# A change to a kernel

A Trainium2 kernel in raw Bass. Each change is traced through the code before it is run; then its result is given, and at the end why.

## The inputs

From the reference program:

~~~python
D_MODEL = 1024
BATCH = 1
SEQ = 1024
DEPTH = 1
HEAD_DIM = 64
MIX_WIDTH = D_MODEL
RWKV_WIDTH = 3 * D_MODEL // 8
LRU_WIDTH = D_MODEL // 4
SBA_WIDTH = MIX_WIDTH - RWKV_WIDTH - LRU_WIDTH
RWKV_HEADS = RWKV_WIDTH // HEAD_DIM
LRU_BLOCKS = LRU_WIDTH // HEAD_DIM
SBA_HEADS = SBA_WIDTH // HEAD_DIM
DECAY_RANK = 64
ICLR_RANK = 64
GATE_RANK = 128
RWKV_GN_EPS = 64e-5
CONV_WIDTH = 4
LRU_C = 8.0
SBA_BLOCK = 128
RWKV_COLS = 3 * RWKV_WIDTH + DECAY_RANK + ICLR_RANK + GATE_RANK
LRU_COLS = 2 * LRU_WIDTH
SBA_COLS = 3 * SBA_WIDTH
IN_COLS = RWKV_COLS + LRU_COLS + SBA_COLS
N_EXPERTS = 16
N_GROUPS = 4
EXPERTS_PER_GROUP = N_EXPERTS // N_GROUPS
TOP_K = 2
D_EXPERT = 512
MOE_BLOCK = 256
ALPHA = (2.0 * DEPTH) ** 0.25
BETA = (8.0 * DEPTH) ** -0.25
LN_EPS = 1e-5
RMS_EPS = 1e-6
kernel_name = 'hymba_rwkv7_rglru_stickbreak_grouped_moe'
~~~

The reference program's inputs, by name, type and shape:

~~~text
x: float32 [1, 1024, 1024]
w_in: float32 [1, 1024, 3072]
shift_mu: float32 [1, 1408]
rwkv_w0: float32 [1, 384]
rwkv_w_up: float32 [1, 64, 384]
rwkv_a0: float32 [1, 384]
rwkv_a_up: float32 [1, 64, 384]
rwkv_g_up: float32 [1, 128, 384]
rwkv_k_k: float32 [1, 384]
rwkv_k_a: float32 [1, 384]
rwkv_r_k: float32 [1, 384]
rwkv_ln_g: float32 [1, 384]
rwkv_ln_b: float32 [1, 384]
lru_conv_w: float32 [1, 4, 256]
lru_conv_b: float32 [1, 256]
lru_wa: float32 [1, 4, 64, 64]
lru_ba: float32 [1, 256]
lru_wx: float32 [1, 4, 64, 64]
lru_bx: float32 [1, 256]
lru_lambda: float32 [1, 256]
lru_norm_g: float32 [1, 256]
sba_norm_g: float32 [1, 384]
w_out: float32 [1, 1024, 1024]
ln1_g: float32 [1, 1024]
ln1_b: float32 [1, 1024]
ln2_g: float32 [1, 1024]
ln2_b: float32 [1, 1024]
router_w: float32 [1024, 16]
router_b: float32 [16]
exp_w_gate: float32 [1, 16, 1024, 512]
exp_w_up: float32 [1, 16, 1024, 512]
exp_w_down: float32 [1, 16, 512, 1024]
~~~

## The kernel

This version passes the check below. Parts that the changes do not touch are left out, as marked.

~~~python
import math
from contextlib import ExitStack
import concourse.bass as bass
from concourse import mybir
F32 = mybir.dt.float32
BF16 = mybir.dt.bfloat16
I32 = mybir.dt.int32
U32 = mybir.dt.uint32
U8 = mybir.dt.uint8
ALU = mybir.AluOpType
ACT = mybir.ActivationFunctionType
AX = mybir.AxisListType
D = 1024
S = 1024
P = 128
# ... lines 16 to 19 left out
C = 64
NPAIR = RW_W // P
RW_T, LRU_T, SBA_T = 11, 4, 6
# ... lines 23 to 26 left out
HB = 512
# ... lines 28 to 32 left out
LEVELS = 6
# ... lines 34 to 37 left out
def wait(e, sem, v):
    if v > 0:
        e.wait_ge(sem, v)
def layer_kernel(nc, t, out):
    ctx = ExitStack()
    with ctx:
        def sb(name, shape, dt=F32):
            return ctx.enter_context(nc.sbuf_tensor(name, shape, dt))
        def sem(name):
            return ctx.enter_context(nc.semaphore(name))
# ... lines 48 to 53 left out
        lower = sb("lower", [P, LEVELS, P], U8)
        upper = sb("upper", [P, LEVELS, P], U8)
        restart = sb("restart", [P, S], BF16)
        vec = sb("vec", [P, 96])
        consts = sb("consts", [P, 8])
        w_up = sb("w_up", [P, RW_W])
        g_up = sb("g_up", [P, RW_W])
        lru_w = sb("lru_w", [P, 2, 2, HD])
        pc = sb("pc", [P, NPAIR, S // C])
        carry = sb("carry", [P, 2])
        RK = sb("RK", [P, RW_T + 6, S])
        RW = RK[:, 0:RW_T, :]
        KB = RK[:, RW_T:RW_T + 6, :]
        YT = sb("YT", [P, KT, S])
        SQ = sb("SQ", [P, 9, S])
        XS = sb("XS", [P, 12, S])
        TT = sb("TT", [P, 3, S])
        SV = SQ[:, 6:9, :].rearrange("p a b -> p (a b)").rearrange("p (n c) -> p n c", c=SBA_W)
        nvec = [0]
        def vcol(n):
            a = nvec[0]
            nvec[0] += n
            return a
        V_MU = vcol(RW_T)
        V_W0, V_A0, V_KK, V_KA, V_RK, V_LNG, V_LNB, V_SG = [vcol(3) for _ in range(8)]
        V_CW, V_CB, V_BA, V_BX, V_LAM, V_LG = vcol(8), vcol(2), vcol(2), vcol(2), vcol(2), vcol(2)
        V_L1G, V_L1B = vcol(KT), vcol(KT)
        V_LAST = nvec[0]
        V_NMU, V_NKA = vcol(RW_T), vcol(3)
        V_C, V_NC, V_L1 = vcol(2), vcol(2), vcol(2)
        assert nvec[0] <= 96
        def v1(i):
            return vec[:, i:i + 1]
        PS = [ctx.enter_context(nc.psum_tensor(f"PS{i}", [P, 2 * HB], F32)) for i in range(4)]
        s_const = sem("consts_loaded")
        s_derived = sem("derived_consts_dve")
        s_lamc = sem("lambda_steps_act")
        s_masks = sem("masks_built_pool")
        s_masksd = sem("masks_built_dve")
        s_x = [sem(f"x_loaded{i}") for i in range(NT)]
        s_w = [sem(f"w_in_loaded{i}") for i in range(4)]
        s_pp = sem("proj_in_psum")
        s_pa = sem("shift_kept_by_act")
        s_pd = sem("shift_done_by_dve")
        s_pe = sem("proj_copied_by_act")
        s_ld, s_la, s_lp = sem("lru_dve"), sem("lru_act"), sem("lru_pe")
        s_rd, s_ra, s_rp = sem("rwkv_dve"), sem("rwkv_act"), sem("rwkv_pe")
# ... lines 101 to 106 stand in the diff
        s_wo, s_rc, s_op = sem("w_out_loaded"), sem("router_consts_loaded"), sem("mixed_in_psum")
        s_xr = [sem(f"x_rows_loaded{i}") for i in range(6)]
        s_n1d, s_n1a = sem("norm1_dve"), sem("norm1_act")
        s_x1p, s_x1t, s_lg = sem("residual_transposed"), sem("residualT_copied"), sem("raw_logits_in_psum")
        s_rtw, s_csp, s_csd = sem("router_weights_scaled"), sem("router_sums_in_psum"), sem("router_consts_dve")
        s_lgt, s_lgd = sem("logit_shift"), sem("logits_done")
        s_rpool, s_q, s_qd, s_qa, s_qp = [sem(f"router_{x}") for x in ("pool", "chain", "dve", "act", "pe")]
        s_tab = sem("block_table_ready")
        s_gh, s_gp, s_gates = sem("gate_one_hots"), sem("gates_in_psum"), sem("block_gates_ready")
        s_acc, s_put, s_gc = sem("sums_initialized"), sem("scatter_tokens_picked"), sem("block_gate_picked")
        s_hot, s_idp, s_idx, s_x1d = [sem(x) for x in ("dispatch_one_hots", "tokens_in_psum", "block_tokens", "x1_stored")]
        s_pick = sem("block_tokens_picked")
        s_third = [sem(f"weight_thirds_loaded{k}") for k in range(5)]
        s_xg, s_xgp, s_ta, s_td = sem("block_rows"), sem("block_transposed"), sem("xgT_act"), sem("xgT_dve")
        s_g1, s_u1, s_si, s_hd = sem("gate_in_psum"), sem("up_in_psum"), sem("silu_done"), sem("hidden_done")
        s_htp, s_htd, s_y1 = sem("hidden_transposed"), sem("hiddenT_copied"), sem("down_in_psum")
        s_hd2, s_htp2, s_hta = sem("hidden_done_2"), sem("hidden_transposed_2"), sem("hiddenT_copied_2_act")
        s_ya, s_yd, s_ys = sem("y_act"), sem("y_dve"), sem("y_stored")
        s_gt = [sem(f"sums_loaded{i}") for i in range(NT)]
        s_tick = [sem("sp_passed_wait"), sem("pool_passed_wait")]
        s_l2, s_n2a, s_out, s_scaled = sem("norm2_consts"), sem("norm2_act"), sem("out_stored"), sem("x1_scaled")
        s_f1, s_f2, s_f3, s_f4 = [sem(f"norm2_{x}") for x in ("moments", "bias", "times_gain", "plus_bias")]
        s_init = sem("identities_set")
        s_tl, s_ul = sem("inverse_level"), sem("inverse_transposed_level")
        s_bz, s_bx, s_bv = sem("z_in_psum"), sem("attn_transposed"), sem("attn_v_in_psum")
        s_bc = sem("attn_carry_kept")
        s_bd, s_ba, s_bt, s_bo = sem("attn_dve"), sem("attn_act"), sem("attnT_copied"), sem("attn_out_copied")
        s_ns = sem("head_squares_act")
        s_na, s_np, s_nd = sem("head_norm_act"), sem("head_norm_pe"), sem("head_norm_dve")
        s_fm, s_fg, s_fq = [sem(f"rwkv_norm_{x}_in_psum") for x in ("means", "gates", "squares")]
        s_f1d, s_f2d, s_f3d, s_f4d = [sem(f"rwkv_norm_{x}") for x in ("centered", "scaled", "biased", "gated")]
        s_fa, s_fb, s_wo2 = sem("rwkv_norm_squared"), sem("rwkv_norm_root"), sem("w_out_late_loaded")
        const_loads = [(vec[:, 0:V_LAST], t["vecs"]), (w_up[:, :], t["lora_up"]), (g_up[:, :], t["g_up"]),
                       (lru_w[:, :, :, :], t["lru_w"])]
        CONSTS = 16 * len(const_loads)
        block = ctx.enter_context(nc.Block())
        def proj_sp(e):
            for ct in range(CT):
                if ct >= 4:
                    wait(e, s_pp, ct - 3)
                e.dma_start(XS[:, 8 + ct % 4, :], t["w_in"][ct]).then_inc(s_w[ct % 4], 16)
                if ct == 0:
                    for kt in range(KT):
                        e.dma_start(XS[:, kt, :], t["xT"][kt]).then_inc(s_x[kt], 16)
            for k in range(1, 4):
                wait(e, s_pp, CT - 4 + k)
                e.dma_start(XS[:, 8 + k, :], t["w_v"][:, (k - 1) * S:k * S]).then_inc(s_w[k], 16)
# ... lines 154 to 160 left out
        def proj_pe(e, n):
            proj_free(e, n)
            acc = PS[n % 2]
            if n < CT:
                wait(e, s_w[n % 4], 16 * (n // 4 + 1))
                for half in range(2):
                    for kt in range(KT):
                        if n == 0 and half == 0:
                            wait(e, s_x[kt], 16)
                        m = e.matmul(acc[:, half * HB:(half + 1) * HB], XS[:, 8 + n % 4, kt * P:(kt + 1) * P],
                                     XS[:, kt, half * HB:(half + 1) * HB], start=kt == 0, stop=kt == KT - 1)
            else:
# ... lines 173 to 177 left out
                for kt in range(KT):
                    m = e.matmul(acc[:, 0:SBA_W], XS[:, kt, i * P:(i + 1) * P], wv[:, kt, :],
                                 start=kt == 0, stop=kt == KT - 1)
            m.then_inc(s_pp, 1)
        def proj_act(e, n):
            wait(e, s_pp, n + 1)
            if n < LRU_T:
                e.copy(YT[:, 3 + n, :], PS[n % 2][:, :]).then_inc(s_pe, 1)
            elif n < RW_END:
                r = n - LRU_T
                wait(e, s_derived, 1)
                e.activation(RW[:, r, :], PS[n % 2][:, :], ACT.Identity, scale=v1(V_NMU + r)).then_inc(s_pa, 1)
            elif n < RW_END + NPAIR:
                e.mul(SQ[:, n - RW_END, :], PS[n % 2][:, :], HD ** -0.5).then_inc(s_pe, 1)
            elif n < CT:
                e.copy(SQ[:, n - RW_END, :], PS[n % 2][:, :]).then_inc(s_pe, 1)
            else:
                e.copy(SV[:, n - CT, :], PS[n % 2][:, 0:SBA_W]).then_inc(s_pe, 1)
        def proj_dve(e, r):
            wait(e, s_pa, r + 1)
            e.scalar_tensor_tensor(RW[:, r, 1:S], PS[(r + LRU_T) % 2][:, 0:S - 1], v1(V_MU + r), RW[:, r, 1:S],
# ... lines 199 to 202 left out
        def lru_bufs(u):
            return KB[:, 3 * u, :], KB[:, 3 * u + 1, :], KB[:, 3 * u + 2, :], TT[:, u, :], YT[:, 3 + u, :], YT[:, 5 + u, :]
        def lru_dve(e, u):
# ... lines 206 to 220 left out
            yield
# ... lines 222 to 232 left out
            yield
# ... lines 234 to 246 left out
            yield
# ... lines 248 to 291 left out
        def heads_sum(e, acc, src):
            for half in range(2):
                m = e.matmul(acc[:, half * HB:(half + 1) * HB], head_ones[:, :], src[:, half * HB:(half + 1) * HB],
                             start=True, stop=True)
            return m
        def lru_pe(e, u, part):
            A, B = lru_bufs(u)[0:2]
            if part < 2:
# ... lines 300 to 304 left out
                for half in range(2):
                    for b in range(2):
                        q = slice(b * HD, (b + 1) * HD)
# ... lines 308 to 314 left out
        def rw_bufs(g):
            T = [TT[:, i, :] for i in range(3)] if g != 1 else [YT[:, 5 + i, :] for i in range(3)]
            return T + [KB[:, g, :], KB[:, 3 + g, :], YT[:, g, :], RW[:, g, :], RW[:, 3 + g, :], RW[:, 6 + g, :]]
        def rw_pre_act(e):
            wait(e, s_pd, RW_T)
            e.activation(RW[0:HD, 9, :], RW[0:HD, 9, :], ACT.Tanh)
            e.activation(RW[:, 10, :], RW[:, 10, :], ACT.Sigmoid).then_inc(s_ra, 1)
# ... lines 322 to 398 left out
        def rw_pe(e, g, part):
            T1, T2, T3, K, B, Y, r, k, v = rw_bufs(g)
            a0, d0 = g * RA + 1, g * RD
            if part == 0:
# ... lines 403 to 407 left out
                for rows, acc in ((slice(0, HD), PS[2]), (slice(HD, P), PS[3])):
                    for half in range(2):
                        m = e.matmul(acc[:, half * HB:(half + 1) * HB], w_up[rows, g * P:(g + 1) * P],
                                     RW[rows, 9, half * HB:(half + 1) * HB], start=True, stop=True)
# ... lines 412 to 423 left out
        def masks_pool(e):
# ... lines 425 to 433 left out
            for dst, src in const_loads:
                e.dma_start(dst, src).then_inc(s_const, 16)
        def masks_dve(e):
# ... lines 437 to 443 left out
            for i, x in enumerate((1e-6, 8 * math.log(2.0), 64e-5, 1e-5)):
# ... lines 445 to 451 left out
            step(e.tensor_single_scalar(ip, ip, C - 1, ALU.bitwise_and))
            step(e.tensor_single_scalar(jf, jf, C - 1, ALU.bitwise_and))
            step(e.tensor_tensor(xr, ip, jf, ALU.bitwise_xor))
            step(e.tensor_copy(xrf, xr))
            step(e.tensor_tensor(dff, jf, ip, ALU.subtract))
            step(e.tensor_tensor(ident2[:, :], ident[:, 0:C], ident[:, C:P], ALU.add))
            step(e.tensor_single_scalar(m1, dff, 0.0, ALU.is_gt))
            step(e.tensor_single_scalar(m2, dff, 0.0, ALU.is_ge))
            for k in range(2):
                step(e.tensor_copy(mask4[:, 2 * k, :], m2[:, 0:C]))
                step(e.tensor_copy(mask4[:, 2 * k + 1, :], m1[:, 0:C]))
            step(e.tensor_single_scalar(m2, dff, 0.0, ALU.is_lt))
            for lv in range(LEVELS):
                step(e.tensor_single_scalar(dff, xrf, float(1 << lv), ALU.is_ge))
                step(e.scalar_tensor_tensor(dff, xrf, float(2 << lv), dff, ALU.is_lt, ALU.mult))
                step(e.tensor_tensor(upper[:, lv, :], dff, m1, ALU.mult))
                step(e.tensor_tensor(lower[:, lv, :], dff, m2, ALU.mult))
            wait(e, s_const, CONSTS)
            e.tensor_scalar(vec[:, V_NMU:V_NMU + RW_T], vec[:, V_MU:V_MU + RW_T], -1.0, 1.0, ALU.mult, ALU.add)\
                .then_inc(s_derived, 1)
            step(e.tensor_scalar(vec[:, V_NKA:V_NKA + 3], vec[:, V_KA:V_KA + 3], -1.0, 1.0, ALU.mult, ALU.add))
            step(e.tensor_scalar(vec[:, V_C:V_C + 2], vec[:, V_LAM:V_LAM + 2], -1.0, 0.0, ALU.mult, ALU.max))
            e.wait_ge(s_lamc, 3)
            step(e.tensor_tensor(vec[:, V_C:V_C + 2], vec[:, V_C:V_C + 2], vec[:, V_L1:V_L1 + 2], ALU.add))
            step(e.tensor_scalar_mul(vec[:, V_NC:V_NC + 2], vec[:, V_C:V_C + 2], -8.0))
            e.tensor_scalar_mul(vec[:, V_C:V_C + 2], vec[:, V_C:V_C + 2], 8.0).then_inc(s_masksd, 1)
        def lam_act(e):
            a = vec[:, V_L1:V_L1 + 2]
            wait(e, s_const, CONSTS)
            e.activation(a, vec[:, V_LAM:V_LAM + 2], ACT.Abs).then_inc(s_lamc, 1)
            e.wait_ge(s_lamc, 1)
            e.activation(a, a, ACT.Exp, scale=-1.0).then_inc(s_lamc, 1)
            e.wait_ge(s_lamc, 2)
            e.activation(a, a, ACT.Ln, bias=1.0).then_inc(s_lamc, 1)
        NTL, NUL, NM1 = LEVELS - 1, LEVELS, LEVELS - 1
        XF = XS[:, :, :].rearrange("p a b -> p (a b)")
        off = [0]
        def lay(n):
            a = off[0]
            off[0] += n
            return XF[:, a:a + n]
        NH = 2 * NPAIR
        KZ, KK, KV, KBC, KKC, KA = 0, 1, 2, 3, 4, 5
        BUF = lay(NPAIR * 9 * P).rearrange("p (g k c) -> p g k c", g=NPAIR, k=9)
        T_, U_, M1 = [lay(NH * C) for _ in range(3)]
        WY = lay(NH * P)
# ... lines 498 to 503 stand in the diff
        ATb = [lay(S) for _ in range(2)]
        assert off[0] <= 12 * S
        def RB(j):
            return PS[2 + j // 2][:, (j % 2) * HB:(j % 2 + 1) * HB]
        pairs3 = lambda x: x.rearrange("p (g c) -> p g c", g=NPAIR)
        GC = NPAIR * C
        DIAG = [slice(0, C), slice(C, P)]
        HEADS = [(g, hh, DIAG[hh], 2 * g + hh) for g in range(NPAIR) for hh in range(2)]
        def block64(x, r, n):
            return x[r, n * C:(n + 1) * C]
        def tile_of(b):
            return slice(b * P, (b + 1) * P), [slice(b * P + c * C, b * P + (c + 1) * C) for c in range(2)]
        def mats_pool(e):
            for b in range(NB):
                tk, _ = tile_of(b)
                wait(e, s_rd, RD * NPAIR)
                if b == 0:
                    wait(e, s_pp, CT + NT)
# ... lines 522 to 530 stand in the diff
                for x in (T_, U_):
                    ins = e.tensor_copy(x.rearrange("p (n c) -> p n c", n=NH), eye)
                ins.then_inc(s_init, 1)
                wait(e, s_hf, b)
                for c in range(2):
                    d = pc[:, :, 2 * b + c:2 * b + c + 1].broadcast_to([P, NPAIR, C])
                    one = ident2[:, :].rearrange("p (o c) -> p o c", o=1).broadcast_to([P, NPAIR, C])
                    ins = e.tensor_tensor(DEC[:, c, :, :], one, d, ALU.mult)
                ins.then_inc(s_dec, 1)
# ... lines 540 to 559 stand in the diff
            wait(e, s_st, j)
            wait(e, s_so, j)
            for g, hh, h, n in HEADS:
                e.matmul(RB(1)[h, g * C:(g + 1) * C], HF[h, c, g, 0:C], ST[h, j % 2, g * C:(g + 1) * C],
                         start=True, stop=True)
            for g, hh, h, n in HEADS:
                ins = e.matmul(RB(1)[h, GC + g * C:GC + (g + 1) * C], ST[h, j % 2, g * C:(g + 1) * C],
                               HF[h, c, g, C:P], start=True, stop=True)
            ins.then_inc(s_ps, 1)
        def state_dve(e, b, c):
            j = 2 * b + c
            _, ck = tile_of(b)
            wait(e, s_ps, j + 1)
            wait(e, s_jg, b + 1)
            e.tensor_tensor(ST[:, (j + 1) % 2, :], RB(1)[:, 0:GC], JG[:, c, GC:2 * GC], ALU.add).then_inc(s_st, 1)
            e.tensor_tensor(KB[:, 0:NPAIR, ck[c]], pairs3(RB(1)[:, GC:2 * GC]), pairs3(JG[:, c, 0:GC]), ALU.add)\
             .then_inc(s_so, 1)
        def mats_pe(e, b):
            tk, ck = tile_of(b)
            wait(e, s_rd, RD * NPAIR)
            wait(e, s_ra, RA * NPAIR + 1)
            wait(e, s_hf, b)
            wait(e, s_jg, b)
            for g in range(NPAIR):
                for k, left in enumerate((KB[:, 3 + g, :], RW[:, 3 + g, :])):
                    for hh, h in enumerate(DIAG):
                        for c, r in enumerate(DIAG):
                            e.matmul(PS[2 + hh][r, g * 4 * C + k * P:g * 4 * C + (k + 1) * P], left[h, ck[c]],
                                     RK[h, g:g + RW_T + 1:RW_T, ck[c]], start=True, stop=True)
            for g in range(NPAIR):
                for hh, h in enumerate(DIAG):
                    for c, r in enumerate(DIAG):
                        ins = e.matmul(PS[2 + hh][r, 4 * GC + g * C:4 * GC + (g + 1) * C], KB[h, g, ck[c]],
# ... lines 593 to 623 stand in the diff
                    level_product(e, b, lv + 1)
# ... lines 625 to 635 stand in the diff
            wait(e, s_st, 2 * b)
            wait(e, s_so, 2 * b)
            for g in range(NPAIR):
                for c, r in enumerate(DIAG):
                    for hh, h in enumerate(DIAG):
                        n = 2 * g + hh
                        ins = e.matmul(RB(c)[h, g * P:(g + 1) * P], WY[r, n * P + C:(n + 1) * P],
                                       BUF[r, g, KBC:KA + 1:KA - KBC, h], start=True, stop=True)
            ins.then_inc(s_pf, 1)
            corners = [(c, r, hh, h) for c, r in enumerate(DIAG) for hh, h in enumerate(DIAG)]
            for g in range(NPAIR):
                for c, r, hh, h in corners:
                    n = 2 * g + hh
                    e.matmul(RB(2 + c)[h, g * C:(g + 1) * C], WY[r, n * P:n * P + C], BUF[r, g, KA, h],
                             start=True, stop=False)
                for c, r, hh, h in corners:
                    e.matmul(RB(2 + c)[h, g * C:(g + 1) * C], BUF[r, g, KV, h], BUF[r, g, KA + 2, h],
                             start=False, stop=True)
                for c, r, hh, h in corners:
                    n = 2 * g + hh
                    e.matmul(RB(2 + c)[h, GC + g * C:GC + (g + 1) * C], BUF[r, g, KBC, h], WY[r, n * P:n * P + C],
                             start=True, stop=False)
                for c, r, hh, h in corners:
                    ins = e.matmul(RB(2 + c)[h, GC + g * C:GC + (g + 1) * C], BUF[r, g, KKC, h], BUF[r, g, KV, h],
                                   start=False, stop=True)
            ins.then_inc(s_pj, 1)
            yield
        def mats_act(e, b):
            yield
            def rows(g, bank):
                wait(e, s_pk, 3 * b + g + 1)
# ... lines 667 to 689 stand in the diff
            yield
# ... lines 691 to 701 stand in the diff
                                        pairs3(PS[2 + hh][:, 4 * GC:5 * GC]))
            ins.then_inc(s_tl, 1)
            for hh, h in enumerate(DIAG):
# ... lines 705 to 722 stand in the diff
                if lv < LEVELS - 1:
                    yield
            yield
            wait(e, s_pf, b + 1)
            wait(e, s_ps, 2 * b)
            wait(e, s_dec, b + 1)
            fh = PS[2][:, :].rearrange("p (c x) -> p c x", c=2)[:, :, 0:NPAIR * P].rearrange("p c (g x) -> p c g x", g=NPAIR)
            e.tensor_tensor(HF[:, :, :, 0:C], fh[:, :, :, 0:C], DEC[:, :, :, :], ALU.add)
            e.tensor_tensor(HF[:, :, :, C:P], fh[:, :, :, C:P], RW[:, 0:NPAIR, tk].rearrange("p g (c t) -> p c g t", c=2),
                            ALU.add).then_inc(s_hf, 1)
            yield
        PIECES = [3, 2, 2, 2, 1, 2, 1, 2, 2, 2, 2, 2, 2]
        KINDS, FIRST = 5, 3
        LEAD = 1
        def side_by_side(mats, piece, beside, e, b, lead=0):
            j = FIRST + b * sum(PIECES)
            for _ in range(lead):
                piece(e, j)
                j += 1
            for k, _ in enumerate(mats(e, b)):
                for _ in range(PIECES[k] - (lead if k == 0 else 0)):
                    piece(e, j)
                    j += 1
                if b == NB - 1:
                    beside(e, k)
        ITEMS = [(half, g) for half in range(2) for g in range(NPAIR)]
        def item(j):
            half, g = ITEMS[j]
            t = slice(half * HB, (half + 1) * HB)
            return g, t, KB[:, g, t], YT[:, g, t], TT[:, 1, (j % 2) * HB:(j % 2 + 1) * HB], RB(j % 2), RB(2 + j % 2)
        def rnorm_means(e, j):
            g, t, O, Y, x, bank, squares = item(j)
            wait(e, s_so, 2 * NB)
            wait(e, s_hf, NB)
            wait(e, s_f4d, j - 1)
            e.matmul(bank, head_ones[:, :], O, start=True, stop=True).then_inc(s_fm, 1)
        def rnorm_gates(e, j):
            g, t, O, Y, x, bank, squares = item(j)
            wait(e, s_f1d, j + 1)
            e.matmul(bank, g_up[:, g * P:(g + 1) * P], RW[:, 10, t], start=True, stop=True).then_inc(s_fg, 1)
            wait(e, s_jg, NB)
            wait(e, s_fa, j + 1)
            wait(e, s_f2d, j - 1)
            e.matmul(squares, head_ones[:, :], x, start=True, stop=True).then_inc(s_fq, 1)
        def rnorm_square(e, j):
            g, t, O, Y, x, bank, squares = item(j)
            wait(e, s_f1d, j + 1)
# ... lines 770 to 792 left out
        SPANS = []
        for n in range(NPAIR * NT):
            i = n % NT // 2 if n % 2 == 0 else NT - 1 - n % NT // 2
            kv = (i + 1) * P
            cuts = [(HB, kv), (0, HB)] if kv > HB else [(0, kv)]
            SPANS += [(n, n // NT, i, lo, hi, lo == cuts[0][0], lo == 0) for lo, hi in cuts]
        NU = len(SPANS)
        BD, BA = 3, 2
        two = lambda x: x.rearrange("p (h c) -> p h c", h=2)
        Z, R2 = two(PS[0][:, :]), two(Rl)
        E2, AT2 = [two(x) for x in Eb], [two(x) for x in ATb]
        BETA2 = two(TT[:, 1, :])
        carried = [sum(not x[6] for x in SPANS[:u]) for u in range(NU + 1)]
        heads = [(hh, slice(hh * HD, (hh + 1) * HD)) for hh in range(2)]
        def sba_pe(e, j):
            step = j % KINDS
            u = j // KINDS - (2, 3, 2, 0, 2)[step]
            if not 0 <= u < NU:
                return
            n, g, i, lo, hi, first, last = SPANS[u]
            tiles = range(lo // P, hi // P)
            if step == 3:
                wait(e, s_pe, LRU_T + SBA_T + NT)
                wait(e, s_ba, BA * u)
                w = hi - lo
                for hh, h in heads:
                    ins = e.matmul(Z[:, hh, 0:w], SQ[h, g, i * P:(i + 1) * P], SQ[h, 3 + g, lo:hi],
                                   start=True, stop=not first)
                if first:
                    for hh, h in heads:
                        ins = e.matmul(Z[:, hh, w - P:w], identb[:, :], causal_neg[:, :], start=False, stop=True)
                ins.then_inc(s_bz, 1)
                return
            if step in (0, 2):
                hh = step // 2
                wait(e, s_bd, BD * (u + 1))
                wait(e, s_bt, 2 * u + hh)
                for k in range(len(tiles)):
                    ins = e.transpose(PS[1][:, k * P:(k + 1) * P], E2[u % 2][:, hh, k * P:(k + 1) * P], ident[:, :])
                ins.then_inc(s_bx, 1)
                return
            half = (len(tiles) + 1) // 2
            if step == 4:
                wait(e, s_bt, 2 * u + 2)
                if first:
                    wait(e, s_bo, n)
            for k in (range(half) if step == 4 else range(half, len(tiles))):
                for hh, h in heads:
                    ins = e.matmul(PS[1][h, HB + (i % 4) * P:HB + (i % 4 + 1) * P],
                                   SV[:, tiles[k], g * P + hh * HD:g * P + (hh + 1) * HD],
                                   AT2[u % 2][:, hh, k * P:(k + 1) * P], start=first and k == 0,
# ... lines 844 to 853 stand in the diff
            if step == 2 and last:
                wait(e, s_bv, u + 1)
                e.copy(YT[:, 5 + g, i * P:(i + 1) * P], PS[1][:, HB + (i % 4) * P:HB + (i % 4 + 1) * P])\
                 .then_inc(s_bo, 1)
            if step == 3:
                wait(e, s_bz, u + 1)
                if u == 0:
                    wait(e, s_pp, CT + NT)
                wait(e, s_bx, 2 * (u - 1) if u > 1 else 0)
                e.activation(E2[u % 2][:, :, 0:w], Z[:, :, 0:w], ACT.Sigmoid, scale=-1.0).then_inc(s_ba, 1)
            if step == 4:
                wait(e, s_bd, BD * u)
                e.activation(BETA2[:, :, 0:w], Z[:, :, 0:w], ACT.Sigmoid).then_inc(s_ba, 1)
        def sba_scan(e, u, hh):
            n, g, i, lo, hi, first, last = SPANS[u]
            w = hi - lo
            keep, R = E2[u % 2][:, hh, 0:w], R2[:, hh, 0:w]
            wait(e, s_bd, BD * u)
            wait(e, s_bc, carried[u])
            if first:
                e.memset(R[:, w - 1:w], 1.0)
            else:
                e.tensor_copy(R[:, w - 1:w], carry[:, hh:hh + 1])
            wait(e, s_ba, BA * u + 1)
            e.tensor_tensor_scan(R[:, 0:w - 1][:, ::-1], keep[:, 1:w][:, ::-1], keep[:, 1:w][:, ::-1],
                                 1.0 if first else carry[:, hh:hh + 1], ALU.mult, ALU.min).then_inc(s_bd, 1)
        def sba_weights(e, u):
            n, g, i, lo, hi, first, last = SPANS[u]
            w = hi - lo
            keep, R = E2[u % 2][:, :, 0:w], R2[:, :, 0:w]
            wait(e, s_bd, BD * u + 2)
            if not last:
                e.tensor_tensor(two(carry[:, :]), R[:, :, 0:1], keep[:, :, 0:1], ALU.mult).then_inc(s_bc, 1)
                wait(e, s_bc, carried[u + 1])
            wait(e, s_ba, BA * u + 2)
# ... lines 889 to 903 stand in the diff
                sba_weights(e, u)
        SN = [(TT[:, 2, :], PS[0]), (TT[:, 1, :], PS[0]), (TT[:, 2, :], PS[1])]
        def snorm_square(e, g):
            wait(e, s_bo, NT * (g + 1))
            if g == 1:
                wait(e, s_bd, BD * NU)
            if g == 2:
                wait(e, s_nd, 1)
            e.activation(SN[g][0], YT[:, 5 + g, :], ACT.Square).then_inc(s_ns, 1)
        def snorm_root(e, g):
            x, sums = SN[g]
            wait(e, s_np, g + 1)
            e.activation(x, sums[:, :], ACT.Ln, scale=1.0 / HD, bias=consts[:, 0:1]).then_inc(s_na, 1)
            wait(e, s_na, 2 * g + 1)
            e.activation(x, x, ACT.Exp, scale=-0.5).then_inc(s_na, 1)
        def snorm_pe(e, g):
            x, sums = SN[g]
            wait(e, s_ns, g + 1)
            wait(e, s_ba, BA * NU)
            wait(e, s_na, 2 * g - 1)
            heads_sum(e, sums, x).then_inc(s_np, 1)
        def beside_act(e, k):
            if k == 2:
                exp_ln(e)
                snorm_square(e, 0)
            if k == 4:
                snorm_square(e, 1)
                snorm_root(e, 0)
            if k == 6:
                snorm_root(e, 1)
            if k == 8:
                snorm_square(e, 2)
            if k == 10:
                snorm_root(e, 2)
        def beside_pe(e, k):
            if k in (3, 5, 9):
                snorm_pe(e, (3, 5, 9).index(k))
            if k >= 7:
                out_pe(e, 0, [(k - 7) % 2], [OUT_KT[(k - 7) // 2]])
        def beside_dve(e, k):
            if k in (5, 8, 11):
                snorm_dve(e, (5, 8, 11).index(k))
        def snorm_dve(e, g):
            wait(e, s_na, 2 * g + 2)
            e.scalar_tensor_tensor(YT[:, 5 + g, :], YT[:, 5 + g, :], v1(V_SG + g), SN[g][0], ALU.mult, ALU.mult)\
                .then_inc(s_nd, 1)
        WO = [SQ[:, i, :] for i in (5, 6, 7, 0, 3, 1, 4, 2)]
        XR = [KB[:, i, :] for i in (3, 4, 5, 0, 1, 2)]
        LN1 = [SQ[:, 8, :], TT[:, 2, :]]
        LN2 = [XS[:, 0, :], XS[:, 1, :]]
        X1 = RW[:, 0:NT, :]
        X1T = TT[:, 0, :]
        RX = RW[:, 8:11, :].rearrange("p a b -> p (a b)")
# ... lines 957 to 961 left out
        before, ones = small(P), small(P)
# ... lines 963 to 979 left out
        def over(x, n):
            return x.rearrange("p (m o) -> p m o", o=1).broadcast_to([P, x.shape[1], n])
        def under(x, n):
            return x.rearrange("p (o m) -> p o m", o=1).broadcast_to([P, n, x.shape[1]])
# ... lines 984 to 1031 left out
        def mixed_sp(e):
            for k, kts in enumerate(((3, 4), (5, 6))):
                wait(e, s_bz, NU // NPAIR * (k + 1))
                for kt in kts:
                    e.dma_start(WO[kt], t["w_out"][kt]).then_inc(s_wo, 16)
            wait(e, s_bz, NU)
            wait(e, s_bv, NU)
# ... lines 1039 to 1041 left out
            for k in range(2):
                e.dma_start(LN1[k], t["ln"][k:k + 1, :].broadcast_to([P, D])).then_inc(s_rc, 16)
# ... lines 1044 to 1046 left out
            wait(e, s_so, 2 * NB)
# ... lines 1048 to 1051 left out
            e.dma_start(rt_b, t["router_b"].broadcast_to([P, E_N])).then_inc(s_rc, 16)
# ... lines 1053 to 1062 left out
        def out_pe(e, i, halves=range(2), kts=OUT_KT):
            for half in halves:
                for kt in kts:
                    if i == 0 and half == 0 and kt == OUT_KT[0]:
                        wait(e, s_ba, BA * NU)
# ... lines 1068 to 1217 left out
        def logits_act(e, i):
            wait(e, s_x1p, i + 1)
            wait(e, s_lg, i)
            e.copy(X1T, PS[2][:, :]).then_inc(s_x1t, 1)
        def router_weights_dve(e):
# ... lines 1223 to 1228 left out
            for k, x in enumerate((rt_w, rt_bias)):
# ... lines 1230 to 1292 left out
        def router_dve(e):
# ... lines 1294 to 1325 left out
            for k, oh in enumerate((oh1, oh2)):
# ... lines 1327 to 1355 left out
            along = lambda x: x.rearrange("p (s o b) -> p s o b", s=2, o=1).broadcast_to([P, 2, NPE, NPE])
            across = lambda x: x.rearrange("p (s a o) -> p s a o", s=2, o=1).broadcast_to([P, 2, NPE, NPE])
# ... lines 1358 to 1371 left out
            twice = lambda x: x.rearrange("p (o m) -> p o m", o=1).broadcast_to([P, 2, NT * E_N])
# ... lines 1373 to 1431 left out
        sums = nc.dram_tensor("sums", (ROWS, D), F32).ap()
        flat = lambda x: x.rearrange("p a b -> p (a b)")
        THIRDS = [[[flat(XS[:, 0:4, :])], [flat(SQ[:, 0:4, :])]],
                  [[flat(XS[:, 4:8, :])], [flat(SQ[:, 4:8, :])]],
                  [[flat(XS[:, 8:12, :])], [flat(KB[:, 0:4, :])]],
                  [[flat(RW[:, 0:4, :])], [flat(RW[:, 4:8, :])]],
                  [[flat(KB[:, 4:6, :]), flat(TT[:, 0:2, :])], [flat(YT[:, 5:8, :]), SQ[:, 8, :]]]]
        FIN = [XS[:, 2, :], XS[:, 3, :], *[SQ[:, i, :] for i in range(4)], KB[:, 4, :], KB[:, 5, :]]
        Xg, XgT, Yb = YT[:, 0, :], YT[:, 1, :], YT[:, 4, :]
        Sg, Hh, HhT = YT[:, 2, 0:HB], YT[:, 2, HB:2 * HB], YT[:, 3, 0:HB]
        def load_third(e, n, k, x):
            j = n % 3
            w, width = t[("w_gate", "w_upx", "w_down")[j]], (E_F, E_F, D)[j]
            src = (w[x] if isinstance(x, int) else w[bass.ds(x, 1)].rearrange("o a b -> (o a) b"))
            src = src.rearrange("(a p) f -> p a f", p=P)
            at = 0
            for piece in THIRDS[n % 5][k]:
                rows = piece.shape[1] // width
                e.dma_start(piece.rearrange("p (a f) -> p a f", f=width), src[:, at:at + rows, :])\
                 .then_inc(s_third[n % 5], 16)
                at += rows
        def third_loaded(n):
            return 16 * (n // 5 + 1) * sum(len(x) for x in THIRDS[n % 5])
        def third_cols(n, k, a, size):
            for piece in THIRDS[n % 5][k]:
                if a < piece.shape[1]:
                    return piece[:, a:a + size]
                a -= piece.shape[1]
        def table(e, at, hi, lo=0):
            return e.value_load(tab[0:1, at:at + 1], min_val=lo, max_val=hi)
# ... lines 1462 to 1466 left out
        def moe_sp(e):
# ... lines 1468 to 1492 left out
            for k in range(2):
                e.dma_start(LN2[k], t["ln"][2 + k:3 + k, :].broadcast_to([P, D])).then_inc(s_l2, 16)
# ... lines 1495 to 1529 left out
        def two_experts(e, acc, rows, n, at, start, stop):
            for k, r in enumerate(DIAG):
                ins = e.matmul(acc[r, :], rows[:, r], third_cols(n, k, at, HB), start=start, stop=stop)
# ... lines 1533 to 1582 left out
        def moe_act(e):
# ... lines 1584 to 1586 left out
            e.copy(XgT[:, 0:HB], PS[1][:, 0:HB]).then_inc(s_ta, 1)
            def body(i):
# ... lines 1589 to 1593 left out
                e.copy(HhT[:, 2 * P:4 * P], PS[2][:, HB:HB + 2 * P]).then_inc(s_hta, 1)
                e.wait_ge(s_xgp, i + 3)
                e.copy(XgT[:, 0:HB], PS[1][:, 0:HB]).then_inc(s_ta, 1)
# ... lines 1597 to 1693 left out
        for u, n in enumerate(LRU_AT):
# ... lines 1695 to 1699 left out
        for g, n in enumerate(RW_AT):
# ... lines 1701 to 1752 left out
    tiles = lambda a: a.reshape(-1, P).T
# ... lines 1754 to 1777 left out
def kernel(**inputs):
# ... lines 1779 to 1783 left out
    t = {k[3:]: nc.dram_tensor(k, v.shape, mybir.dt.from_np(v.dtype), kind="ExternalInput").ap()
# ... lines 1785 to 1789 left out
~~~

## The check

Each version is built for the chip and then run in the instruction-level simulator with its race detector on. The run must end, and the outputs must be finite and agree with the reference within bounds. A version can fail by a data race, a semaphore race, a deadlock, NaN or inf, wrong values, a read of memory that it has not written, or a refusal by the build. The simulator fills memory that was never written with NaN and refuses most reads of bytes that still belong to an earlier tile.

## Change 1, to the kernel above

~~~diff
--- before.py
+++ after.py
@@ -101,6 +101,8 @@
         s_pq, s_pk, s_pz, s_pm = [sem(f"delta_{x}_in_psum") for x in ("products", "rows", "z", "level")]
         s_pt, s_pu, s_pw, s_pf = [sem(f"delta_{x}_in_psum") for x in ("inverse", "inverse_transposed", "wy", "fh")]
         s_pj, s_ps = [sem(f"delta_{x}_in_psum") for x in ("jg", "state")]
+        s_px = sem("inverse_start_in_psum")
+        s_ks = sem("keys_turned_pool")
         s_mk, s_tok, s_zc, s_m1 = [sem(f"delta_{x}") for x in ("products_masked", "rows_copied", "z_copied", "level_copied")]
         s_wy, s_hf, s_jg, s_st, s_so = [sem(f"delta_{x}") for x in ("wy_copied", "fh_added", "jg_copied", "state", "out")]
         s_mo, s_dec = sem("delta_rows_decayed"), sem("delta_decay_diagonals")
@@ -498,6 +500,7 @@
         JG = WY.rearrange("p (c x) -> p c x", c=2)
         HF = lay(2 * NPAIR * P).rearrange("p (c g x) -> p c g x", c=2, g=NPAIR)
         BKC = lay(2 * NPAIR * P).rearrange("p (k g c) -> p k g c", k=2, g=NPAIR)
+        KS = lay(2 * P).rearrange("p (g t) -> p g t", g=2)
         DEC = lay(2 * NPAIR * C).rearrange("p (c g x) -> p c g x", c=2, g=NPAIR)
         ST = lay(2 * NPAIR * C).rearrange("p (s x) -> p s x", s=2)
         Eb = [lay(S) for _ in range(2)]
@@ -522,9 +525,15 @@
                 wait(e, s_pk, 3 * b)
                 dec = pc[:, :, 2 * b:2 * b + 2].rearrange("p g (c o) -> p g c o", o=1).broadcast_to([P, NPAIR, 2, C])
                 for k, src in enumerate((KB[:, 3:6, tk], RW[:, 3:6, tk])):
-                    ins = e.tensor_tensor(BKC[:, k, :, :].rearrange("p g (c t) -> p g c t", c=2),
+                    e.tensor_tensor(BKC[:, k, :, :].rearrange("p g (c t) -> p g c t", c=2),
                                           src.rearrange("p g (c t) -> p g c t", c=2), dec, ALU.mult)
-                ins.then_inc(s_mo, 1)
+                for g, h, to in ((0, slice(0, P), KS[:, 0, :]), (1, DIAG[0], KS[DIAG[0], 1, :])):
+                    ins = e.tensor_copy(to.rearrange("p (c t) -> p c t", c=2),
+                                        KB[h, g, tk].rearrange("p (c t) -> p c t", c=2)[:, ::-1, :])
+                ins.then_inc(s_ks, 1)
+                wait(e, s_ks, b + 1)
+                e.tensor_copy(KS[DIAG[1], 1, :], KB[DIAG[1], 1, tk]).then_inc(s_mo, 1)
+                wait(e, s_mo, b + 1)
                 wait(e, s_pm, NM1 * b)
                 wait(e, s_pw, b)
                 eye = ident2[:, :].rearrange("p (o c) -> p o c", o=1).broadcast_to([P, NH, C])
@@ -540,20 +549,30 @@
         def keep_clock(e, bank, n):
             for _ in range(n):
                 e.matmul(bank, identb[:, :], restart[:, 0:bank.shape[1]], start=True, stop=True)
-        def same_chunk(e, acc, left, right):
-            for g, hh, h, n in HEADS:
-                for r in DIAG:
-                    ins = e.matmul(block64(acc, r, n), left(r, g, h, n), right(r, g, h, n), start=True, stop=True)
+        QUARTERS = [(n // 2, DIAG[n % 2], n, c, DIAG[c], DIAG[c ^ (n < NPAIR)])
+                    for i in range(NPAIR) for n in (i, i + NPAIR) for c in range(2)]
+        blocks = lambda x: x.rearrange("p (n c) -> p n c", c=C)
+        def spread(acc):
+            return blocks(acc[:, :])[:, 0:16:3, :]
+        def in_quarters(e, acc, product):
+            for g, h, n, c, r, q in QUARTERS:
+                to, left, right = product(g, h, n, c, r, q)
+                ins = e.matmul(acc[to, 3 * n * C:(3 * n + 1) * C], left, right, start=True, stop=True)
             return ins
-        a1 = lambda r, g, h, n: BUF[r, g, KA + 1, h]
-        of_t, of_u, of_m1 = [lambda r, g, h, n, x=x: block64(x, r, n) for x in (T_, U_, M1)]
         def level_product(e, b, lv):
             wait(e, s_tl, b * NTL + lv)
             if lv == 1:
                 wait(e, s_mk, 2 * (b + 1))
-            else:
-                wait(e, s_m1, b * NM1 + lv - 1)
-            same_chunk(e, RB(3), a1, of_t).then_inc(s_pm, 1)
+            in_quarters(e, PS[2 + lv % 2], lambda g, h, n, c, r, q: (q, BUF[r, g, KA + 1, h], block64(T_, r, n)))\
+                .then_inc(s_pm, 1)
+        def level_inverse(e, b, lv):
+            in_quarters(e, PS[3 - lv % 2], lambda g, h, n, c, r, q: (r, block64(U_, q, n), block64(M1, q, n)))\
+                .then_inc(s_pt, 1)
+        def level_transposed(e, b, lv):
+            for g, h, n, c, r, q in QUARTERS:
+                ins = e.matmul(block64(RB(2 * (lv % 2)), q, n), block64(M1, q, n), block64(U_, q, n),
+                               start=True, stop=True)
+            ins.then_inc(s_pu, 1)
         def state_pe(e, b, c):
             j = 2 * b + c
             wait(e, s_hf, b + 1)
@@ -593,31 +612,41 @@
                                        KB[h, 3 + g, ck[c]], start=True, stop=True)
             ins.then_inc(s_pq, 1)
             yield
+            def start(hh):
+                for g, h, n, c, r, q in QUARTERS:
+                    if n < 4 and n % 2 == hh:
+                        ins = e.matmul(block64(RB(1), q, n), KB[h, 3 + g, ck[c]], KB[h, g, ck[c]], start=True, stop=True)
+                return ins
             def rows(g, bank):
-                for k, src in enumerate((KB[:, g, tk], RW[:, 6 + g, tk], BKC[:, 0, g, :], BKC[:, 1, g, :])):
+                for k, src in enumerate((KS[:, g, :] if g < 2 else KB[:, g, tk], RW[:, 6 + g, tk], BKC[:, 0, g, :], BKC[:, 1, g, :])):
                     ins = e.transpose(RB(bank)[:, k * P:(k + 1) * P], src, ident[:, :])
                 ins.then_inc(s_pk, 1)
             wait(e, s_mo, b + 1)
             wait(e, s_tl, b * NTL + 1)
             wait(e, s_mk, 2 * b + 1)
+            start(0)
             rows(0, 0)
-            rows(1, 1)
+            start(1).then_inc(s_px, 1)
             level_product(e, b, 1)
-            wait(e, s_tok, 3 * b + 2)
-            rows(2, 1)
             yield
             for lv in range(1, LEVELS):
                 wait(e, s_m1, b * NM1 + lv)
                 wait(e, s_ul, b * NUL + lv)
                 if lv < LEVELS - 1:
-                    same_chunk(e, RB(2), of_u, of_m1).then_inc(s_pt, 1)
-                same_chunk(e, RB(0), of_m1, of_u).then_inc(s_pu, 1)
-                if lv == 1:
-                    wait(e, s_tok, 3 * b + 3)
-                    same_chunk(e, RB(1), lambda r, g, h, n: BUF[r, g, KA + 3, h],
-                               lambda r, g, h, n: BUF[r, g, KV, h]).then_inc(s_pz, 1)
+                    wait(e, s_tok, 3 * b + (1, 2, 2, 3)[lv - 1])
+                    if lv == 3 and b > 0:
+                        wait(e, s_st, 2 * b - 1)
+                        wait(e, s_so, 2 * b - 1)
+                    level_inverse(e, b, lv)
+                else:
+                    wait(e, s_st, 2 * b)
+                    wait(e, s_so, 2 * b)
+                    in_quarters(e, PS[2], lambda g, h, n, c, r, q: (q, BUF[r, g, KA + 3, h], BUF[r, g, KV, h]))\
+                        .then_inc(s_pz, 1)
+                level_transposed(e, b, lv)
+                if lv in (1, 3):
+                    rows(lv // 2 + 1, 3)
                 if lv in (2, 4) and b > 0:
-                    wait(e, s_zc, b + 1)
                     state_pe(e, b - 1, lv // 2 - 1)
                 yield
                 if lv < LEVELS - 1:
@@ -625,11 +654,9 @@
                     yield
             wait(e, s_ul, (b + 1) * NUL)
             wait(e, s_zc, b + 1)
-            wait(e, s_m1, (b + 1) * NM1)
-            for g, hh, h, n in HEADS:
-                for r in DIAG:
-                    ins = e.matmul(PS[3][r, n * P:(n + 1) * P], block64(U_, r, n), BUF[r, g, KZ:KK + 1, h],
-                                   start=True, stop=True)
+            for g, h, n, c, r, q in QUARTERS:
+                at = n // NPAIR * HB + n % NPAIR * P
+                ins = e.matmul(PS[3][r, at:at + P], block64(U_, q, n), BUF[q, g, KZ:KK + 1, h], start=True, stop=True)
             ins.then_inc(s_pw, 1)
             yield
             wait(e, s_wy, b + 1)
@@ -667,23 +694,26 @@
                 e.copy(BUF[:, g, KK:KKC + 1, :], RB(bank).rearrange("p (k c) -> p k c", k=4)).then_inc(s_tok, 1)
             def level(lv):
                 wait(e, s_pm, b * NM1 + lv)
-                e.copy(M1, RB(3)[:, 0:NH * C]).then_inc(s_m1, 1)
+                e.copy(blocks(M1), spread(PS[2 + lv % 2])).then_inc(s_m1, 1)
             rows(0, 0)
-            rows(1, 1)
             level(1)
-            rows(2, 1)
             yield
-            wait(e, s_pz, b + 1)
-            e.copy(BUF[:, :, KZ, :], pairs3(RB(1)[:, 0:NH * C])).then_inc(s_zc, 1)
+            rows(1, 3)
             yield
             for lv in range(2, LEVELS):
                 level(lv)
                 yield
+                if lv == 3:
+                    rows(2, 3)
+                if lv == LEVELS - 1:
+                    wait(e, s_pz, b + 1)
+                    e.copy(BUF[:, :, KZ, :].rearrange("p g (h c) -> p g h c", h=2),
+                           spread(PS[2]).rearrange("p (g h) c -> p g h c", h=2)).then_inc(s_zc, 1)
                 yield
             wait(e, s_pw, b + 1)
             wait(e, s_st, 2 * b)
             wait(e, s_so, 2 * b)
-            e.copy(WY, PS[3][:, 0:NH * P]).then_inc(s_wy, 1)
+            e.copy(JG[:, :, :], PS[3][:, :].rearrange("p (c x) -> p c x", c=2)[:, :, 0:2 * GC]).then_inc(s_wy, 1)
             yield
             wait(e, s_pj, b + 1)
             e.copy(JG[:, :, :], PS[3][:, :].rearrange("p (c x) -> p c x", c=2)[:, :, 0:2 * GC]).then_inc(s_jg, 1)
@@ -691,11 +721,12 @@
         def mats_dve(e, b):
             tk, ck = tile_of(b)
             def level(x, mask, lv, src):
-                return e.copy_predicated(pairs3(x), mask[:, lv:lv + 1, :].broadcast_to([P, NPAIR, P]), src)
+                x = blocks(x)
+                return e.copy_predicated(x, mask[:, lv:lv + 1, 0:C].broadcast_to(x.shape), src)
+            wait(e, s_init, b + 1)
+            wait(e, s_pq, b + 1)
             if b == 0:
                 e.memset(ST[:, 0, :], 0.0)
-            wait(e, s_init, b + 1)
-            wait(e, s_pq, b + 1)
             for hh in range(2):
                 ins = e.copy_predicated(T_.rearrange("p (g h c) -> p g h c", g=NPAIR, h=2)[:, :, hh, :],
                                         lower[:, 0:1, 0:C].broadcast_to([P, NPAIR, C]),
@@ -705,18 +736,20 @@
                 e.tensor_tensor(BUF[:, :, KA:KA + 4, h], PS[2 + hh][:, 0:4 * GC].rearrange("p (g k c) -> p g k c", g=NPAIR, k=4),
                                 mask4[:, :, :].rearrange("p (o k) c -> p o k c", o=1).broadcast_to([P, NPAIR, 4, C]),
                                 ALU.mult).then_inc(s_mk, 1)
+            yield
             wait(e, s_mk, 2 * (b + 1))
-            level(U_, upper, 0, BUF[:, :, KA + 1, :]).then_inc(s_ul, 1)
-            yield
+            level(U_[:, 4 * C:6 * C], upper, 0, blocks(BUF[:, 2, KA + 1, :]))
+            wait(e, s_px, b + 1)
+            level(U_[:, 0:4 * C], upper, 0, blocks(RB(1)[:, 0:4 * C])).then_inc(s_ul, 1)
             yield
             for lv in range(1, LEVELS):
                 if lv < LEVELS - 1:
                     wait(e, s_tl, b * NTL + lv)
                     wait(e, s_pt, b * (NTL - 1) + lv)
-                    level(T_, lower, lv, pairs3(RB(2)[:, 0:NH * C])).then_inc(s_tl, 1)
+                    level(T_, lower, lv, spread(PS[3 - lv % 2])).then_inc(s_tl, 1)
                 wait(e, s_ul, b * NUL + lv)
                 wait(e, s_pu, b * (NUL - 1) + lv)
-                level(U_, upper, lv, pairs3(RB(0)[:, 0:NH * C])).then_inc(s_ul, 1)
+                level(U_, upper, lv, blocks(RB(2 * (lv % 2))[:, 0:NH * C])).then_inc(s_ul, 1)
                 if lv in (2, 4) and b > 0:
                     state_dve(e, b - 1, lv // 2 - 1)
                 yield
@@ -844,10 +877,18 @@
                                    stop=last and k == len(tiles) - 1)
             if (step == 1) == (len(tiles) > 1):
                 ins.then_inc(s_bv, 1)
+        def sba_turned(e, u, hh):
+            if 0 <= u < NU:
+                w = SPANS[u][4] - SPANS[u][3]
+                wait(e, s_bx, 2 * u + hh + 1)
+                wait(e, s_bv, u - 1)
+                e.copy(AT2[u % 2][:, hh, 0:w], PS[1][:, 0:w]).then_inc(s_bt, 1)
         def sba_act(e, j):
             step = j % KINDS
+            if step in (0, 2):
+                sba_turned(e, j // KINDS - 2, step // 2)
             u = j // KINDS - (3 if step == 2 else 0)
-            if not 0 <= u < NU:
+            if not 0 <= u < NU or step < 2:
                 return
             n, g, i, lo, hi, first, last = SPANS[u]
             w = hi - lo
@@ -889,15 +930,9 @@
             e.tensor_tensor(keep, BETA2[:, :, 0:w], R, ALU.mult).then_inc(s_bd, 1)
         def sba_dve(e, j):
             step = j % KINDS
-            u = j // KINDS - (2, 1, 2, 1, 0)[step]
+            u = j // KINDS - (0, 1, 0, 1, 0)[step]
             if not 0 <= u < NU:
                 return
-            if step in (0, 2):
-                hh = step // 2
-                w = SPANS[u][4] - SPANS[u][3]
-                wait(e, s_bx, 2 * u + hh + 1)
-                wait(e, s_bv, u - 1)
-                e.tensor_copy(AT2[u % 2][:, hh, 0:w], PS[1][:, 0:w]).then_inc(s_bt, 1)
             if step in (1, 4):
                 sba_scan(e, u, step % 4)
             if step == 3:
~~~

### Trace

1. The hunks, in order.
- Semaphores `s_px`, `s_ks` are added.
- `KS`, 2·P columns, is laid into `XF` between `BKC` and `DEC`; later buffers move up by 256.
- `mats_pool`: three copies from `KB` into `KS`; `s_mo` moves to the last; waits on `s_ks`, `s_mo`.
- `same_chunk` becomes `QUARTERS`, `spread`, `in_quarters`; level products go to `PS[2 + lv % 2]`, inverses to `PS[3 - lv % 2]`, transposed levels to `RB(2 * (lv % 2))`; the `s_m1` wait in `level_product` goes.
- `mats_pe`: `start` writes `RB(1)`, increments `s_px`; `rows` 1 and 2 go to `RB(3)`; Z moves to level 5 in `PS[2]`; `s_zc` wait before `state_pe` goes.
- WY matmuls get new columns; their `s_m1` wait goes.
- `mats_act`: new sources and order; WY copied through `JG`.
- `mats_dve`: `level` works on 64-blocks; the `ST` memset moves below two waits; level 0 of `U_` splits in two.
- `mats_dve` level sources follow the new banks.
- The `AT2` copy moves from VectorE to ScalarE (`sba_turned`).
- `sba_dve` loses steps 0 and 2.

2. Space. NPAIR=3, NH=6, C=64. BUF 3456, T_/U_/M1 1152, WY 768, HF 768, BKC 768, KS 256, DEC 384, ST 384, Eb 2048, ATb 2048: 12032 columns, 48128 bytes. `R2 = two(Rl)` needs another buffer; the line defining `Rl` is left out. If it is a `lay(S)`, the passing total would be 11776+1024=12800 > 12288, so it is not laid there at full S. At 12032 the assert holds.

3. `QUARTERS`. Order n = 0,3,1,4,2,5; q = DIAG[c^1] for n<3, DIAG[c] for n≥3. `spread` takes blocks 0,3,…,15: columns 0,192,384 (bank 0) and 576,768,960 (bank 1, ending at 1024). No block straddles a bank. So heads 0–2 sit in bank 0 and heads 3–5 in bank 1.

4. Row tiles per bank. The Trainium skill, "PSUM — Partial Sum Buffer", states that TensorE writes from different row tiles into one bank and quadrant collide, while column tiles may share a bank. `level_product`, n=0: c=0 is row tile 0 to partitions 64:128, c=1 is row tile 64 to partitions 0:64, both in bank 0. Then n=1, c=0 is again row 0 to 64:128. Within bank 0, row 0 always writes the upper quadrants and row 64 the lower; bank 1 is unswapped. `level_inverse` and the WY matmuls (row q, out r, `at = n // NPAIR * HB + …`) keep the same one-to-one pairing per bank. `level_transposed` has row q, out q: one-to-one.

5. `start`. Row tile is h, output q in `RB(1)`. `start(0)`: n=0,2, row 0, both halves. `start(1)`: n=3,1, row 64, both halves of the same bank. Does anything part them? Between them stands `rows(0, 0)`, four full 128-row transposes into `RB(0)`, with no wait. The Trainium skill, "TensorE: Matmul & The Clock Gate", states that matmuls start and end in program order and run concurrently on distinct row groups; a full-array instruction conflicts with both row groups, so the two sets are not adjacent. Whether the detector counts that as separation the Trainium skill does not say; this stays open as a risk.

6. `RB(1)` before `start`. It holds PS[2] columns 512:960 of the products, read by VectorE: columns 768:960 by the first `copy_predicated` (`s_tl`) and 0:768 by the hh=0 mask (`s_mk`). `wait(e, s_tl, b * NTL + 1)` and `wait(e, s_mk, 2 * b + 1)` close both. `level_product(1)` writes PS[3] after `s_mk ≥ 2(b+1)`.

7. PS[3] across levels, b=0. PE: product 1 → PS[3]. ACT `level(1)` reads it, `s_m1`=1. lv=1 waits `s_m1≥1`, `s_ul≥1` (VectorE has read `RB(1)`), `s_tok≥1` (ACT has read `RB(0)`); inverse → PS[2]; transposed → `RB(2)`; `rows(1,3)` → `RB(3)`. Product 2 → PS[2] after `s_tl≥2`, the read of the inverse. lv=2: `s_m1≥2`, `s_ul≥2` frees `RB(2)`, `s_tok≥2` frees `RB(3)`; inverse → PS[3]; transposed → `RB(0)`; state → `RB(1)`, free since `s_m1`. Product 3 → PS[3] after `s_tl≥3`. All ordered.

8. lv=3 to 5. lv=3 inverse → PS[2]: `s_ul≥3` frees `RB(0)`, `s_st`, `s_so ≥ 2b-1` free `RB(1)` (state j=2b−2 increments to 2b−1). Product 4 → PS[2] after `s_tl≥4`. lv=4: `s_tok≥3b+3`, `s_ul≥4`, then PS[3], `RB(0)`, state into `RB(1)`. Product 5 → PS[3] after `s_tl≥5`. lv=5: Z → PS[2] after `s_ul≥5`, `s_st/s_so ≥ 2b`; its operand `KV` for g=2 is covered by the earlier `s_tok` wait. Transposed → `RB(2)` after `s_m1≥5`. WY → PS[3] after `s_ul ≥ 6(b+1)` and `s_zc`. The removed `s_m1` waits are subsumed.

9. Overwrites of `M1`. ACT `level(lv+1)` waits `s_pm`, incremented by a matmul that follows the readers of `M1` in PE order, so completion covers them. Two engines in one bank: ACT reads `RB(3)` while VectorE reads `RB(2)`; ACT reads Z in PS[2] while VectorE reads `RB(2)`. Different banks throughout.

10. Layouts. `U_`, `M1`, Z for n<3 hold chunk c at q. `KK` must match: g=0 (n=0,1) both swapped, `KS[:, 0]` reversed in chunk; g=1 has n=2 swapped (`DIAG[0]` reversed) and n=3 plain; g=2 plain. Level 0: `start` gives B^T K per chunk at q, the same product as `KA + 1` (k=0, second half `KB[:, g]`), masked by `upper[0]`. Blocks 4,5 come unswapped from `BUF[:, 2]`. Masks depend on `ip & 63`, so columns 0:C serve both halves; `eye` is symmetric across halves. WY copy: column n//3·384 + n%3·128 = n·128, shape [P,2,384]. Values agree.

11. Pool. `KS` is overwritten after `wait(e, s_pk, 3 * b)`, all transposes of b−1. Each copy keeps its partitions; the third writes bytes disjoint from the second. `s_mo` rides on the last copy, issued after `s_ks ≥ b+1`, which sits on the second copy. The `BKC` writes now carry no increment of their own; they precede on the same queue and each core serves its partitions in order. The passing code put one increment on the last of two. Same-partition order per core closes it. The negative step is on a middle dim of an SBUF read. `KB[:, 0:3, ck]` is overwritten by `state_dve(b)` only after block b+1 level 2, long after these reads.

12. The memset of `ST` now follows `s_init ≥ 1`, which follows `s_pp ≥ CT+NT`; `XS` is free of the projection. It is covered for PE by `s_hf`.

13. `sba_turned`. ACT at step 0 waits `s_bx ≥ 2u+1`, produced by PE at the same j, which needs `s_bd ≥ 3(u+1)` (weights at j=5(u+1)+3, earlier) and `s_bt ≥ 2u` (earlier). `s_bv ≥ u−1` is earlier. Both `RB`-free PS[1] banks: the transpose copy reads bank 0, the output copy bank 1. `step < 2` drops nothing printed. `sba_dve` steps 1, 3, 4 keep their offsets.

14. Deadlock. Per yield k: PE k=2 needs ACT `rows(0,0)`, `level(1)` (ACT k=1) and VectorE level 0 (after its first yield, needing `s_px` from PE k=1). ACT `rows(1,3)` at k=2 needs PE k=2; `rows(2,3)` at k=6 needs PE k=6; Z at k=10 needs PE k=10. Yield counts: PE and ACT unchanged, VectorE still two before the loop. Attention pieces depend on equal or earlier j. No cycle appears.

15. Forecast. No certain fault was found. The riskiest new access is `start(1)` into `RB(1)` from another row tile than `start(0)`, parted only by `rows(0, 0)`; its reader is closed by `wait(e, s_px, b + 1)`. A bank conflict there is possible; a pass is expected.

Verdict before the run: it passes the check (chance of passing: 66 in 100).

### Result

The version failed with a data race.

~~~text
PsumBankConflict: PSUM bank conflict (core 0): PE WRITE(PS2) and the earlier PE WRITE(PS2) both use PSUM bank 5, partitions 0-31, and nothing orders them: the earlier instruction is PE instruction #488 and engine PE is only synchronized with PE instructions through #480. PSUM collision: two Tensor Engine matmuls from different row tiles (stationary operands at SBUF partitions 0 and 64, tiling mode 64x64) write the same PSUM bank quadrant (partitions 0-63 and 0-63) without ordering. The PE array runs different row tiles of one tiling mode concurrently; on trn2 this is NRT error 1004 (PSUM_COLLISION) at 4 or more fp32 columns per matmul and silently wrong sums at 1-2 columns.
Prior Instruction I-4809 :  PE Matmult out=[dt.float32@PS2_set+640:[[1024, 64], [1, 64]]] in=[dt.float32@RK_set+12352:[[17408, 64], [1, 64]], dt.float32@RK_set+15424:[[17408, 64], [1, 64]]] start_tensor_calc=True stop_tensor_calc=True tile_size=(64, 64) tile_position=(0, 0) 
Current Instruction I-4814 :  PE Matmult out=[dt.float32@PS2_set+704:[[1024, 64], [1, 64]]] in=[dt.float32@RK_set+1126400:[[17408, 64], [1, 64]], dt.float32@RK_set+1129472:[[17408, 64], [1, 64]]] start_tensor_calc=True stop_tensor_calc=True tile_size=(64, 64) tile_position=(64, 0) 
  Fi
~~~

## Trying a fix

Step 5 found it: I-4809 is `start(0)`'s block n=2 (`PS2` column 640), I-4814 `start(1)`'s n=3 (704), row tiles 0 and 64, partitions 0-63. For the checker, `rows(0, 0)` by itself orders nothing between them. A repair needs a completion wait between them; that call's `s_pk` increment already supplies one.

~~~diff
--- before.py
+++ after.py
@@ -627,4 +627,5 @@
             start(0)
             rows(0, 0)
+            wait(e, s_pk, 3 * b + 1)
             start(1).then_inc(s_px, 1)
             level_product(e, b, 1)
~~~

The last transpose of `rows(0, 0)` raises `s_pk` to 3b+1 after `start(0)` has ended, so `start(1)` begins only then. Later increments of `s_pk` follow this wait on the same queue, so the count cannot race, and the wait depends only on work already issued. The other `QUARTERS` groups keep one row tile per bank and quadrant or wait on a reader. A second fault hidden in the Pool or ScalarE hunks remains the main risk. Chance of passing: 83 in 100.

The patched version passed the check.

The run confirms that a PE wait on the `s_pk` increment of `rows(0, 0)` orders the two `start` calls for the checker; the patched version was not run on a chip. The patch cures the fault. The wait is not the only repair, as the try has it: two `start` calls that write different banks would need no wait between them. The patch gives up any overlap of `start(1)`, and of `level_product(e, b, 1)` behind it, with the transposes; that product writes `PS[3]` and could be issued ahead of the wait. The Pool and ScalarE hunks were not tested alone.

## Why change 1 failed

The rule comes from the message and from the Trainium skill, "PSUM — Partial Sum Buffer": two row tiles of one tiling mode writing one bank and quadrant need software ordering, even at disjoint columns. Before the change `same_chunk` sent row tile `r` to output `r`, so each row tile kept its own quadrants.

On a chip an overlap would raise error 1004. Whether four transposes prevent the overlap was not run.

The trace in hindsight. Step 5 found the pair and left it open as a risk, but played it down with a reason that is no order for the checker: "a full-array instruction conflicts with both row groups, so the two sets are not adjacent". The page cited there gives program order of starts and ends. That an intervening matmul holds a later one until an earlier write has landed was assumed. The PSUM page cited in step 4 puts this synchronization on software, and the code of change 1 has no increment on `start(0)` and no PE wait between `start(0)` and `start(1)`. That called for a forecast of failure.

Step 15 is right that `wait(e, s_px, b + 1)` closes the VectorE reader, and the patched version keeps that line. It calls a bank conflict possible; its fault is to expect a pass although no printed line orders the two writers.

Step 7 is headed b=0 yet lists "state → `RB(1)`", which runs only for `b > 0`. Step 11 covers the `BKC` writes by "Same-partition order per core", which is a wrong ground: the Q7 cores are counted from the operand's start partition, so on partitions 64 to 127 the last copy runs on other cores than the `BKC` writes did. `s_mo` still covers them, because each core takes its instructions in order and a Pool instruction completes only when all eight cores have signalled.

To carry over. When a change sends matmuls from different row tiles of one tiling mode into one PSUM bank and quadrant, look for an explicit PE drain between them, or for a completion increment on the first set, or on a later matmul or transpose of the same queue, and a PE wait before the second, on that increment or on one of another engine that has itself waited on it. Other matmuls issued in between do not by themselves count as that order for the checker.
